# A change to a kernel

A Trainium2 kernel in raw Bass. Each change is traced through the code before it is run; then its result is given, and at the end why.

## The inputs

From the reference program:

~~~python
D_MODEL = 2048
BATCH = 1
SEQ = 512
DEPTH = 1
DEC_BATCH = 1
DEC_SEQ = 32
PAST_LEN = 256
CHUNK = 64
N_META = 16
MIX_WIDTH = D_MODEL
HEAD_DIM = 128
ATTN_WIDTH = MIX_WIDTH // 2
CONV_WIDTH = MIX_WIDTH - ATTN_WIDTH
N_HEADS = ATTN_WIDTH // HEAD_DIM
CONV_GROUP = 128
CONV_K = 3
D_FF = ((8 * D_MODEL // 3 + 255) // 256) * 256
IN_WIDTH = 3 * ATTN_WIDTH + 3 * CONV_WIDTH
SPLITS = [ATTN_WIDTH, 2 * ATTN_WIDTH, 3 * ATTN_WIDTH, 3 * ATTN_WIDTH + CONV_WIDTH, 3 * ATTN_WIDTH + 2 * CONV_WIDTH]
Q_BLOCK = 128
EPS = 1e-6
SB_SCALE = HEAD_DIM ** -0.5
kernel_name = "hymba_stickbreak_shortconv_stream_step"
_drawn_inputs = setup_inputs
def setup_inputs(seed: int = 0) -> dict:
    key = jax.random.key(seed)
    ks = jax.random.split(key, 20)
    f32 = jnp.float32
    def nrm(k, shape, scale):
        return jax.random.normal(k, shape, f32) * scale
    def gain(k, shape):
        return 1.0 + 0.05 * jax.random.normal(k, shape, f32)
    return {
        "x_prompt": nrm(ks[0], (BATCH, SEQ, D_MODEL), 1.0),
        "x_sample": nrm(ks[1], (DEC_BATCH, DEC_SEQ, D_MODEL), 1.0),
        "cache_k": nrm(ks[2], (DEPTH, DEC_BATCH, PAST_LEN, N_HEADS, HEAD_DIM), 1.0),
        "cache_v": nrm(ks[3], (DEPTH, DEC_BATCH, PAST_LEN, N_HEADS, HEAD_DIM), 1.0),
        "state_conv": nrm(ks[4], (DEPTH, DEC_BATCH, CONV_K - 1, CONV_WIDTH), 1.0),
        "meta": nrm(ks[5], (N_META, D_MODEL), 1.0),
        "w_in": nrm(ks[6], (DEPTH, D_MODEL, IN_WIDTH), D_MODEL ** -0.5),
        "w_out": nrm(ks[7], (DEPTH, MIX_WIDTH, D_MODEL), MIX_WIDTH ** -0.5),
        "conv_w": nrm(ks[8], (DEPTH, CONV_K, CONV_WIDTH), CONV_K ** -0.5),
        "g_pre_mix": gain(ks[9], (DEPTH, D_MODEL)),
        "g_post_mix": gain(ks[10], (DEPTH, D_MODEL)),
        "g_attn_out": gain(ks[11], (DEPTH, ATTN_WIDTH)),
        "g_conv_out": gain(ks[12], (DEPTH, CONV_WIDTH)),
        "g_pre_ffn": gain(ks[13], (DEPTH, D_MODEL)),
        "g_post_ffn": gain(ks[14], (DEPTH, D_MODEL)),
        "w_gate": nrm(ks[15], (DEPTH, D_MODEL, D_FF), D_MODEL ** -0.5),
        "w_up": nrm(ks[16], (DEPTH, D_MODEL, D_FF), D_MODEL ** -0.5),
        "w_down": nrm(ks[17], (DEPTH, D_FF, D_MODEL), D_FF ** -0.5),
    }
def setup_inputs(seed=0):
    import zlib
    import numpy as np
    out = dict(_drawn_inputs(seed))
    spreads = {}
    factors = {}
    for name, (base, spread) in spreads.items():
        noise = np.random.default_rng([zlib.crc32(name.encode()), seed]).standard_normal(out[name].shape)
        drawn = base * np.exp(spread * noise) if base else spread * noise
        out[name] = __import__('jax').numpy.asarray(drawn.astype(out[name].dtype))
    for name, factor in factors.items():
        out[name] = (out[name] * factor).astype(out[name].dtype)
    return out
~~~

## The kernel

This version passes the check below. Parts that the changes do not touch are left out, as marked.

~~~python
from contextlib import ExitStack
import concourse.bass as bass
from concourse import mybir
F32 = mybir.dt.float32
F32R = mybir.dt.float32r
ALU = mybir.AluOpType
ACT = mybir.ActivationFunctionType
P = 128
EPS = 1e-6
def build_layer(nc, x_prompt, x_sample, cache_k, cache_v, state_conv, meta, w_in, w_out, conv_w,
                g_pre_mix, g_post_mix, g_attn_out, g_conv_out, g_pre_ffn, g_post_ffn,
                w_gate, w_up, w_down,
                y_prompt, y_sample, new_k_prompt, new_v_prompt, new_conv_prompt,
                new_k_sample, new_v_sample, new_conv_sample, h_scratch):
    D = x_prompt.shape[2]
    SEQ = x_prompt.shape[1]
    NMETA = meta.shape[0]
    TP = NMETA + SEQ
    TS = x_sample.shape[1]
    T = TP + TS
    HALF = T // 2
    LATE = slice(NMETA, T)
    LHALF = (T - NMETA) // 2
    KC = D // P
    HEADS = cache_k.shape[3]
    GROUPS = conv_w.shape[2] // P
    PAST = cache_k.shape[2]
    DFF = w_gate.shape[2]
    TAIL = TP % P
    MAIN = TP - TAIL
    QB = MAIN // P
    SCALE = float(P) ** -0.5
    assert ((T - NMETA) % 4, QB, TAIL, TS, PAST, HEADS, GROUPS) == (0, 4, 16, 32, 2 * P, 8, 8)
    TK = 8
    LEAD = 3
    SLOTS = 4
    PAIR_T = 12
    IN_T = PAIR_T * (HEADS + GROUPS) // 2
    OUT_T = 2 * KC
    FB = 4
    NFB = DFF // P // FB
    FF_T = FB * 4 + KC // 2
    FF_CH = 2 * FB + KC
    CH_OUT = IN_T // 2
    CH_FF = CH_OUT + KC
    T_OUT = IN_T
    T_FF = IN_T + OUT_T
    B1, B3 = 512, 512 + 384
    B2 = 1024
    BT = B2 + 256
    BC = BT + QB * TAIL
    BTT = BC + 2 * TS
# ... lines 53 to 58 stand in the diff
    C_PREFFN, C_POSTFFN = 88, 104
    NCOL = 120
    with ExitStack() as ctx:
        def sb(name, shape, dt=F32):
            return ctx.enter_context(nc.sbuf_tensor(name, shape, dt))
        def sem(name):
            return ctx.enter_context(nc.semaphore(name))
        act_hi = sb("act_hi", [P, KC, T], F32R)
        act_lo = sb("act_lo", [P, KC, T], F32R)
# ... lines 68 to 77 left out
        buf_e = sb("buf_e", [P, T])
        ff_hi = sb("ff_hi", [P, FB, T], F32R)
        ff_lo = sb("ff_lo", [P, FB, T], F32R)
        ident = sb("ident", [P, P])
        neg1_r = sb("neg1", [P, P], F32R)
        neg1 = neg1_r[:, :].bitcast(F32)
        cols = sb("cols", [P, NCOL])
        eps = sb("eps", [P, 1])
        sq_sums = sb("sq_sums", [P, 2, QB + 1])
# ... lines 87 to 113 left out
        end = D + 4 * T + P
        squares_out = misc[:, end:end + D].rearrange("p (s n) -> p s n", s=2)
        assert end + D <= at
        squares = [buf_e[:, LATE], w_raw[:, RAW:RAW + T - NMETA]]
        y_tok = w_raw[:, 0:4 * (QB + 1) * P].rearrange("p (s j f) -> p s j f", s=4, j=5)
        ps = ctx.enter_context(nc.psum_tensor("ps", [P, 8, 512], F32))
        acc = [ps[:, 2 * s:2 * s + 2, 0:HALF] for s in range(2)]
        acc_late = [ps[:, 2 * s:2 * s + 2, 0:LHALF] for s in range(2)]
        def x_bank(c, j):
            n = P if j < QB else TAIL + TS
# ... lines 124 to 130 stand in the diff
        cols_turned = sem("cols_turned")
        cols_ready = sem("cols_ready")
        x_turned = sem("x_turned")
# ... lines 134 to 137 left out
        x_squared = sem("x_squared")
        x_summed = sem("x_summed")
        diag_ready = sem("diag_ready")
# ... lines 141 to 143 left out
        ms_ready = sem("ms_ready")
# ... lines 145 to 148 left out
        lo_ready = sem("lo_ready")
        first_used = sem("first_used")
        chunk_done = sem("chunk_done")
        chunk_copied = sem("chunk_copied")
# ... lines 153 to 161 left out
        ends_copied = sem("ends_copied")
# ... lines 163 to 181 left out
        n2_log = sem("n2_log")
# ... lines 183 to 197 left out
        f_split = sem("f_split")
# ... lines 199 to 208 left out
        def tile_no(phase, k):
            per, r, first = phase
# ... lines 211 to 213 left out
        def loads_of(phase, k):
            per, r, first = phase
            return r * (per // 2) + (first + k) // 2 + 1
        def tile_used(phase, k):
            per, r, first = phase
# ... lines 219 to 241 left out
        def round_weights(phase, k):
            t = tile_no(phase, k)
            nc.scalar.wait_ge(w_loaded[k % 2], 16 * loads_of(phase, k))
            if not known(t) or t >= SLOTS:
                nc.scalar.wait_ge(*tile_used(phase, k - SLOTS))
            nc.scalar.copy(w_hi[:, k % SLOTS, :], raw_slot(k)).then_inc(hi_ready, 1)
        def rest_of_weights(phase, k):
            t = tile_no(phase, k)
            nc.vector.wait_ge(hi_ready, t + 1)
            nc.vector.tensor_tensor(w_lo[:, k % SLOTS, :], raw_slot(k),
                                    w_hi[:, k % SLOTS, :].bitcast(F32),
                                    ALU.subtract).then_inc(lo_ready, 1)
        def multiply(slot, nk, width, col, x_hi, x_lo, x_at, out, ks, first, last):
            half = out.shape[2]
            token = T - 2 * half
            hi = w_hi[:, slot, :].rearrange("p (k n) -> p k n", k=nk)
            lo = w_lo[:, slot, :].rearrange("p (k n) -> p k n", k=nk)
            for k in ks:
                for w, x, begins, ends in ((hi, x_hi, first and k == 0, False), (hi, x_lo, False, False),
                                           (lo, x_hi, False, last and k == nk - 1)):
                    for h in range(2):
                        mm = nc.tensor.matmul(out[:, h, :], w[:, k, col:col + width],
                                              x[:, x_at + k, token + h * half:token + (h + 1) * half],
                                              start=begins, stop=ends)
            return mm
# ... lines 267 to 271 left out
        AW = HEADS * P
        h_scr = h_scratch
        @block.sync
# ... lines 275 to 281 stand in the diff
                    sp.dma_start(x_tok[j][:, f], xp[j * P - NMETA:(j + 1) * P - NMETA, f])\
                      .then_inc(x_loaded[j][h], 16)
                sp.dma_start(x_tok[QB][0:TAIL, f], xp[SEQ - TAIL:SEQ, f]).then_inc(x_loaded[QB][h], 16)
                sp.dma_start(x_tok[QB][TAIL:TAIL + TS, f], x_sample[0][:, f]).then_inc(x_loaded[QB][h], 16)
            def load(phase, k, src):
                t = tile_no(phase, k)
                if not known(t) or t >= 2:
                    sp.wait_ge(lo_ready, t - 1)
                dst = raw_slot(k).rearrange("p (k n) -> p k n", k=src.shape[-2])
                sp.dma_start(dst, src).then_inc(w_loaded[k % 2], 16)
            def load_pair(p, bases):
                phase = (PAIR_T, p, 0)
                q = 2 * (p if bases[0] < 3 * AW else p - HEADS // 2)
                for k in range(PAIR_T):
                    u, c, half = k // 6, k % 6 // 2, k % 2
                    load(phase, k, w_in_v[:, TK * half:TK * (half + 1), :]
# ... lines 298 to 300 left out
            CONV_COLS = (3 * AW, 3 * AW + GROUPS * P, 3 * AW + 2 * GROUPS * P)
            phase0 = (PAIR_T, 0, 0)
            def load_first(k):
# ... lines 304 to 312 stand in the diff
                sp.wait_ge(h_left, c + 1)
                sp.wait_ge(h_right, c + 1)
                sp.dma_start(h_scr[:, c, :], h_ring[:, c % 4, :]).then_inc(h_stored[c % 4], 16)
            for k in range(4, PAIR_T):
                load_first(k)
            with sp.Fori(0, HEADS // 2 - 1) as r:
# ... lines 319 to 328 left out
            sp.wait_ge(mixed, HEADS + GROUPS)
            sp.wait_ge(conv_stored, 32)
            sp.wait_ge(k_stored, 48 * HEADS)
            for j in range(2):
                sp.wait_ge(v_stored[j], 48 * HEADS // 2)
# ... lines 334 to 338 left out
            with sp.Fori(0, NFB) as b:
                phase = (FF_T, b, T_FF)
# ... lines 341 to 355 left out
        def _(pe):
# ... lines 357 to 359 left out
            def chunk(phase, k, no, points, x_wait=None):
                if not known(no) or no >= 2:
                    pe.wait_ge(chunk_copied, no - 1)
                out = (acc if phase[0] == PAIR_T else acc_late)[(k // 2) % 2]
                for half in range(2):
                    pe.wait_ge(lo_ready, tile_no(phase, k + half) + 1)
                    for part in range(2):
                        for kk in halves_of_tile[part]:
                            if x_wait is not None:
                                pe.wait_ge(*x_wait(TK * half + kk))
                            mm = multiply((k + half) % SLOTS, TK, P, 0, *acts, TK * half, out, [kk],
                                          half == 0, half == 1)
                        if part == 0:
                            points[2 * half]()
                    mm.then_inc((first_used, chunk_done)[half], 1)
                    points[2 * half + 1]()
# ... lines 376 to 380 left out
            for c in range(KC + 2):
                if c < KC:
                    if c >= 3:
                        pe.wait_ge(h_left, c - 2)
                        pe.wait_ge(h_right, c - 2)
# ... lines 386 to 393 stand in the diff
                if c >= 2:
                    k = c - 2
                    if k % TK == 0:
                        pe.wait_ge(lo_ready, k // TK + 1)
                    pe.wait_ge(x_ready, k + 1)
                    mm = multiply(k // TK, TK, P, 0, act_hi, act_lo, k // TK * TK, acc[0], [k % TK],
                                  k < TK, k >= TK)
                    if k % TK == TK - 1:
# ... lines 402 to 414 stand in the diff
                    if part:
                        pe.wait_ge(sq_made, KC * r)
                    for h, bank in enumerate((bank_a, bank_b)):
                        mm = nc.tensor.matmul(bank[:, 0:LHALF], neg1[:, :], x[:, h * LHALF:(h + 1) * LHALF],
                                              start=part == 0, stop=part == 1)
                mm.then_inc(ms_ready, 1)
            def into(out, w, x, start=False):
                return nc.tensor.matmul(out, w, x, start=start, stop=True, skip_group_check=True)
            def scores(a):
                pe.wait_ge(chunk_copied, 3 * a + 3)
# ... lines 425 to 441 left out
            def exponents(a):
# ... lines 443 to 454 left out
                for j in range(1, QB):
                    n = MAIN - j * P
                    for i in range(j):
                        end = key_block_at[i] % 512 + MAIN - i * P
# ... lines 459 to 488 left out
            def norm_ends(n, bank=None):
                if bank is None:
                    pe.wait_ge(n1_log, n + 1)
                    bank = bank_d
                into(bank[:, 256:256 + T - MAIN], neg1[:, :], buf_e[:, MAIN:T], start=True)\
                    .then_inc(n2_ready, 1)
            def turn_cache(i, *bank_free):
                pe.wait_ge(kc_loaded, 16 * (i + 1))
                pe.wait_ge(*bank_free)
                for j in range(2):
                    mm = turn(bank_d[:, j * P:(j + 1) * P], kc_tok[:, j, :], P)
                mm.then_inc(kc_turned, 1)
            def turn_main(src, done, copied, bank_free):
                pe.wait_ge(*copied)
                pe.wait_ge(*bank_free)
                for j in range(QB):
                    mm = turn(bank_d[:, j * P:(j + 1) * P], src[:, j * P:(j + 1) * P], P)
                mm.then_inc(done, 1)
            def turn_ends(i):
                pe.wait_ge(k_copied, i + 1)
                for j, src in enumerate((vT, kT)):
                    turn(bank_d[0:TAIL, j * P:(j + 1) * P], src[:, MAIN:TP], P)
                    mm = turn(bank_d[0:TS, (2 + j) * P:(3 + j) * P], src[:, TP:T], P)
                mm.then_inc(ends_turned, 1)
            def walk(p, u, i, at_point, begin=0):
                for c in range(begin, 3):
                    points = [at_point.get(4 * c + m, lambda: None) for m in range(1, 5)]
                    chunk((PAIR_T, p, 0), 6 * u + 2 * c, 3 * i + c, points)
            def head(p, u, i, has_attention, has_norm):
                a, n = i - 1, i - 2
                def after_first_tile():
                    if has_attention:
# ... lines 521 to 538 stand in the diff
                    at_point[9] = lambda: attend(a, (u + 1) % 2, (v_copied, i + 1))
# ... lines 540 to 546 stand in the diff
                if first_pair and u == 0:
                    def after_first_tile():
                        scores(last)
                        norm_main(last - 1, ends_copied, HEADS)
                    at_point = {1: lambda: turn_ends(last), 2: after_first_tile,
                                4: lambda: norm_ends(last - 1), 7: lambda: exponents(last),
                                9: lambda: attend(last, last % 2, (n2_log, last))}
                else:
                    at_point = {6: lambda: norm_main(i - 1, n2_log, i - 1), 8: lambda: norm_ends(i - 1)}
# ... lines 556 to 569 left out
            no_points = [lambda: None] * 4
            def last_norm_and_rows():
                norm_main(HEADS + GROUPS - 1, n2_log, HEADS + GROUPS - 1)
                norm_ends(HEADS + GROUPS - 1, bank_c)
                pe.wait_ge(u_ends, GROUPS)
# ... lines 575 to 607 stand in the diff
                    for o in range(2):
                        no = ch + 2 * FB + 2 * m + o
                        pe.wait_ge(chunk_copied, no - 1)
                        for kk in range(FB):
                            if m == 0 and o == 0:
                                pe.wait_ge(ff_ready, b * FB + kk + 1)
                            mm = multiply(k % SLOTS, FB, P, o * P, *hidden, 0, acc_late[o], [kk],
                                          True, True)
                        mm.then_inc(chunk_done, 1)
# ... lines 617 to 620 left out
            for c in range(KC):
# ... lines 622 to 625 left out
                for j in range(QB + 1):
                    n = P if j < QB else TS
                    at_t = NMETA + j * P
                    mm = turn(ps[0:n, 2 * s + j // 3, (j % 3) * P:(j % 3 + 1) * P],
                              resid[:, c, at_t:at_t + n], P)
                mm.then_inc(y_turned, 1)
        @block.scalar
        def _(act):
            A = nc.scalar.activation
# ... lines 635 to 643 left out
            def store_head(prompt, sample, i, src, done):
                act.dma_start(prompt[bass.ds(i, 1), 0:MAIN, :].rearrange("h (j p) d -> p (h j) d", p=P),
                              src[:, 0:QB, :]).then_inc(done, 16)
                act.dma_start(prompt[bass.ds(i, 1), MAIN:TP, :].rearrange("h p d -> p (h d)"),
                              src[0:TAIL, QB, :]).then_inc(done, 16)
                act.dma_start(sample[bass.ds(i, 1), :, :].rearrange("h p d -> p (h d)"),
                              src[0:TS, QB + 1, :]).then_inc(done, 16)
            def make_rstd(r):
                A(sq_sums[:, 1, r:r + 1], eps[:, 0:1], ACT.Ln)
                act.wait_ge(ms_ready, r + 1)
                out = rstd[:, LATE if r else slice(0, T)]
                if r:
                    A(out.rearrange("p (h t) -> p h t", h=2), ps[:, 4:6, 0:LHALF], ACT.Ln,
                      scale=-1.0 / D, bias=eps[:, 0:1]).then_inc(ms_log, 1)
                else:
                    A(out[:, 0:MAIN], bank_a[:, 0:MAIN], ACT.Ln, scale=-1.0 / D, bias=eps[:, 0:1])
                    A(out[:, MAIN:T], bank_b[:, 0:T - MAIN], ACT.Ln, scale=-1.0 / D, bias=eps[:, 0:1])\
                        .then_inc(ms_log, 1)
                act.wait_ge(ms_log, r + 1)
                A(out, out, ACT.Exp, scale=-0.5).then_inc(rstd_ready, 1)
# ... lines 664 to 667 left out
            def norm_finish(n, bank=bank_d):
                act.wait_ge(n2_ready, n + 1)
                A(buf_e[:, MAIN:T], bank[:, 256:256 + T - MAIN], ACT.Ln, scale=-1.0 / P, bias=eps[:, 0:1])\
                    .then_inc(n2_log, 1)
                act.wait_ge(n2_log, n + 1)
                A(buf_e[:, :], buf_e[:, :], ACT.Exp, scale=-0.5).then_inc(norm_ready, 1)
# ... lines 674 to 681 left out
            def soft_finish(a):
                act.wait_ge(abs_ready, a + 1)
                A(soft, soft, ACT.Exp, scale=-1.0).then_inc(exp_ready, 1)
                act.wait_ge(exp_ready, a + 1)
                A(soft, soft, ACT.Ln, bias=1.0).then_inc(log_ready, 1)
            def softplus_high(a):
                act.wait_ge(sp_ready, a + 1)
                A(sp_hi, relu, ACT.Copy).then_inc(sp_hi_ready, 1)
# ... lines 690 to 694 left out
            def square_mix(src, n, ready):
# ... lines 696 to 698 left out
                A(buf_e[:, :], src, ACT.Square).then_inc(sq_ready, 1)
            def square_row(src, r, c, par):
# ... lines 701 to 705 left out
                A(out, src, ACT.Square).then_inc(sq_made, 1)
# ... lines 707 to 710 left out
                rows = rows.rearrange("a (g p) -> (a g) p", p=P)
                act.dma_start(col_rows[at_col:at_col + rows.shape[0], :], rows).then_inc(cols_loaded, 16)
# ... lines 713 to 728 stand in the diff
                    act.wait_ge(h_stored[c % 4], 16 * (c // 4))
                    act.wait_ge(x_ready, c - 3)
# ... lines 731 to 736 stand in the diff
                    copy_right(c + 1)
                if c == 0:
                    act.wait_ge(cols_ready, 1)
                act.wait_ge(h_left, c + 1)
# ... lines 741 to 753 stand in the diff
                            act.wait_ge(kc_turned, i)
                        load_cache(kc_v, i, kc_tok, kc_loaded)
                        if has_norm:
                            norm_log_main(n)
                        if has_attention:
                            soft_begin(a)
                    if s == 1:
                        if not has_attention:
                            make_rstd(0)
# ... lines 763 to 774 stand in the diff
                        if has_attention:
                            square_mix(buf_g[:, :], a, (o_copied, a + 1))
                            act.wait_ge(o_ready, i)
                        load_cache(vc_v, i, vc, vc_loaded)
# ... lines 779 to 784 stand in the diff
                            norm_log_main(last - 1)
# ... lines 786 to 797 stand in the diff
                            square_mix(buf_g[:, :], last, (o_copied, HEADS))
                        continue
                    if first_pair and s == 0:
                        norm_log_main(last)
                    if s == 1:
                        if first_pair:
# ... lines 804 to 811 left out
            with act.Fori(1, HEADS // 2) as p:
                for u in range(2):
                    head(p, u, 2 * p + u, True, True)
            for u in range(2):
                group(HEADS // 2, u, HEADS + u, first_pair=True)
# ... lines 817 to 838 stand in the diff
               .then_inc(conv_stored, 16)
            act.dma_start(new_conv_sample[0, 0].rearrange("a (g p) -> (a g) p", p=P),
                          rows[2 * GROUPS:4 * GROUPS, :]).then_inc(conv_stored, 16)
            def out_round(q, k_from):
                for k in range(4):
                    if k >= k_from:
                        round_weights((4, q, T_OUT), k + LEAD)
                    if k % 2:
                        c = 2 * q + k // 2
                        act.wait_ge(chunk_done, c + CH_OUT + 1)
                        square_row(acc_late[k // 2], 1, c, k // 2)
            act.wait_ge(mixed, end)
# ... lines 851 to 854 left out
            act.wait_ge(chunk_done, CH_FF)
            for c in range(KC):
                act.wait_ge(*h2_made(c))
# ... lines 858 to 871 stand in the diff
                        if first and f == 0:
                            act.wait_ge(gate_scaled, 1)
                        else:
                            act.wait_ge(chunk_copied, ch + 2 * f + 1)
                        A(buf_e[:, LATE], buf_g[:, LATE], ACT.Exp, scale=-1.0).then_inc(e_neg, 1)
                    if f < FB and k % 4 == 3:
                        act.wait_ge(chunk_copied, ch + 2 * f + 2)
                        nc.scalar.copy(ff_hi[:, f, LATE], buf_g[:, LATE]).then_inc(ff_hi_ready, 1)
                    if last and f >= FB:
                        for c in (2 * (k - 4 * FB), 2 * (k - 4 * FB) + 1):
                            act.wait_ge(chunk_copied, ch + 2 * FB + c + 1)
# ... lines 883 to 898 left out
        def _(dve):
            V = nc.vector
# ... lines 901 to 904 left out
            def copy_chunk(no, par, out, scale=None):
                dve.wait_ge(chunk_done, no + 1)
                if scale is None:
                    ins = V.tensor_tensor(in_halves(out[:, 0:T]), acc[par], in_halves(rstd[:, :]), ALU.mult)
                else:
                    ins = V.scalar_tensor_tensor(out=in_halves(out[:, 0:T]), in0=acc[par], scalar=scale,
# ... lines 911 to 923 left out
            def softplus(a):
                dve.wait_ge(log_ready, a + 1)
                V.tensor_tensor(relu, relu, soft, ALU.add).then_inc(sp_made, 1)
# ... lines 927 to 933 left out
            def conv(g):
                dve.wait_ge(u_ends, g + 1)
                taps = [column(g + C_CONVW + GROUPS * j) for j in range(3)]
                for j in range(3):
                    if j:
                        dve.wait_ge(conv_step, 4 * g + j)
                    for to, n, at_u in ((0, TP, 0), (TP, TS, TP + 2)):
                        x = uext[:, at_u + j:at_u + j + n]
                        if j == 0:
                            last = V.tensor_scalar(vT[:, to:to + n], x, taps[0], None, ALU.mult)
                        else:
                            last = V.scalar_tensor_tensor(out=vT[:, to:to + n], in0=x, scalar=taps[j],
                                                          in1=vT[:, to:to + n], op0=ALU.mult, op1=ALU.add)
                    last.then_inc(conv_step, 1)
                dve.wait_ge(conv_step, 4 * g + 3)
                V.tensor_tensor(vT[:, 0:T], vT[:, 0:T], qT[:, 0:T], ALU.mult).then_inc(conv_step, 1)
            def conv_input(no, par, g):
                dve.wait_ge(chunk_done, no + 1)
# ... lines 952 to 954 left out
                V.tensor_tensor(uext[:, 4 + TP:4 + T], acc[par][:, 1, TP - HALF:HALF], kT[:, TP:T],
                                ALU.mult).then_inc(chunk_copied, 1)
                state = cols[:, C_STATE:C_STATE + 2 * GROUPS].rearrange("p (a g) -> p a g", a=2)
                V.tensor_copy(uext[:, 2 + TP:4 + TP].unsqueeze(2), state[:, :, bass.ds(g, 1)])
                dve.wait_ge(chunk_copied, no + 1)
                V.tensor_copy(ulast[:, 0:2, bass.ds(g, 1)], uext[:, TP:2 + TP].unsqueeze(2))
                V.tensor_copy(ulast[:, 2:4, bass.ds(g, 1)], uext[:, 2 + T:4 + T].unsqueeze(2))\
                    .then_inc(u_ends, 1)
            V.memset(eps[:, :], EPS)
# ... lines 964 to 977 stand in the diff
                    copy_left(c + 1)
                dve.wait_ge(x_hi_ready, c + 1)
                V.scalar_tensor_tensor(out=act_lo[:, c, :], in0=h_ring[:, s, :], scalar=column(C_PREMIX + c),
                                       in1=act_hi[:, c, :].bitcast(F32), op0=ALU.mult,
# ... lines 982 to 1020 stand in the diff
                            dve.wait_ge(v_stored[u], 48 * p)
                        V.tensor_copy(vtok[:, u, 0:QB, :], bank_d.rearrange("p (j d) -> p j d", d=P))\
                            .then_inc(v_copied, 1)
                        if has_attention:
# ... lines 1025 to 1036 left out
            def group(p, u, i, first_pair=False):
                last, g, no = HEADS - 1, i - HEADS, 3 * i
                begins = first_pair and u == 0
                for s in range(6):
                    rest_of_weights((PAIR_T, p, 0), 6 * u + s + LEAD)
                    if s == 0:
                        if begins:
                            ends(last, last % 2)
                        else:
                            conv(g - 1)
                    if s == 1:
                        if not begins:
# ... lines 1049 to 1056 stand in the diff
                        softplus_rest(last)
                    if s == 3:
                        copy_chunk(no + 1, (3 * u + 1) % 2, kT)
                        dve.wait_ge(chunk_copied, no + 2)
                        V.tensor_tensor(kT[:, 0:T], kT[:, 0:T], rstd[:, :], ALU.mult).then_inc(c_scaled, 1)
# ... lines 1062 to 1073 left out
            for u in range(2):
                group(HEADS // 2, u, HEADS + u, first_pair=True)
            with dve.Fori(HEADS // 2 + 1, (HEADS + GROUPS) // 2) as p:
                for u in range(2):
                    group(p, u, 2 * p + u)
            def mix_rest(c):
# ... lines 1080 to 1093 stand in the diff
                for k in range(4):
                    if k >= k_from:
                        rest_of_weights((4, q, T_OUT), k + LEAD)
                    if k % 2:
# ... lines 1098 to 1100 left out
                        V.tensor_scalar(in_halves(out), acc_late[k // 2], column(c + C_POSTMIX), None,
                                        ALU.mult).then_inc(chunk_copied, 1)
# ... lines 1103 to 1111 left out
            for c in range(-2, KC):
                if c + 2 < KC:
                    V.tensor_tensor(wide_c[:, c + 2, LATE], wide_c[:, c + 2, LATE], rstd[:, LATE], ALU.mult)\
                        .then_inc(scaled, 1)
                if 0 <= c + 1 < KC and h2_adder(c + 1) == 0:
                    add_to_stream(c + 1, scaled, h2_ready)
                if c >= 0:
                    dve.wait_ge(f_hi, c + 1)
# ... lines 1120 to 1133 stand in the diff
                        if k % 4 == 1:
                            dve.wait_ge(chunk_done, ch + 2 * f + 1)
                            if first and f == 0:
                                V.tensor_copy(in_halves(wide_c[:, 0, LATE]), acc_late[0])\
                                    .then_inc(chunk_copied, 1)
                                dve.wait_ge(chunk_copied, ch + 1)
# ... lines 1140 to 1142 left out
                            else:
                                dve.wait_ge(ff_ready, b * FB + f)
                                V.tensor_tensor(in_halves(gate), acc_late[0], in_halves(one_over_rms),
                                                ALU.mult).then_inc(chunk_copied, 1)
                        step = b * 4 * FB + 4 * f
                        if k % 4 == 2:
                            dve.wait_ge(e_neg, b * FB + f + 1)
                            V.tensor_scalar(sigmoid, sigmoid, 1.0, None, ALU.add).then_inc(ff_step, 1)
# ... lines 1151 to 1153 left out
                            V.tensor_tensor(gate, gate, sigmoid, ALU.mult).then_inc(ff_step, 1)
# ... lines 1155 to 1164 left out
                    else:
                        for o in range(2):
# ... lines 1167 to 1169 left out
                            ins = V.tensor_copy(y, acc_late[o]) if first else V.tensor_tensor(y, acc_late[o], y, ALU.add)
# ... lines 1171 to 1183 left out
        def add_square(pool, r, c):
            total, square = buf_g[:, LATE], squares[c % 2]
            pool.wait_ge(sq_made, KC * (r - 1) + c + 1)
            if c == 0:
                ins = nc.gpsimd.tensor_copy(total, square)
            else:
                pool.wait_ge(sq_added, (KC - 1) * (r - 1) + c)
                ins = nc.gpsimd.tensor_tensor(total, total, square, ALU.add)
            ins.then_inc(sq_added, 1)
        @block.gpsimd
        def _(pool):
# ... lines 1195 to 1239 left out
def kernel(**inputs):
# ... lines 1241 to 1248 left out
    _, seq, d = inputs["x_prompt"].shape
    _, ts, _ = inputs["x_sample"].shape
    tp = inputs["meta"].shape[0] + seq
    depth, _, _, heads, hd = inputs["cache_k"].shape
# ... lines 1253 to 1261 left out
~~~

## The check

Each version is built for the chip and then run in the instruction-level simulator with its race detector on. The run must end, and the outputs must be finite and agree with the reference within bounds. A version can fail by a data race, a semaphore race, a deadlock, NaN or inf, wrong values, a read of memory that it has not written, or a refusal by the build. The simulator fills memory that was never written with NaN and refuses most reads of bytes that still belong to an earlier tile. The race detector takes semaphore waits and drains, with what follows from them, as order. Queue order serves between TensorE's matmuls and transposes, except in the row-tile case below; on another engine it does not order a compute instruction's write after an earlier compute instruction's read, whatever the distance. It also counts as data races, when nothing orders them, two engines on one PSUM bank and 32-partition quadrant, reads included; two matmuls from different row tiles of one tiling mode into one bank and quadrant; and two Pool instructions in which different Q7 cores both read or both write the same 16 partitions, the cores being counted from each operand's start partition. A wait on an engine's compute instruction covers its earlier compute instructions. Most reads of SBUF or PSUM bytes last written under another tensor's name are refused, padding included.

## Change 1, to the kernel above

~~~diff
--- before.py
+++ after.py
@@ -53,6 +53,7 @@
     BNN = BTT + TAIL
     ZW = BNN + TS
     key_block_at = [0, B1, B2, B3]
+    x_parts = [0, KC // 4, KC // 2, KC]
     C_STATE, C_CONVW = 0, 16
     C_PREMIX, C_POSTMIX = 40, 56
     C_ATTN, C_CONV = 72, 80
@@ -124,7 +125,7 @@
             return ps[:, 2 + 2 * (c % 3) + j // 3, (j % 3) * P:(j % 3) * P + n]
         bank_a, bank_b, bank_c, bank_d = (ps[:, 4 + j, :] for j in range(4))
         score_banks = [bank_a, bank_b, bank_c]
-        x_loaded = [[sem(f"x_loaded{j}_{h}") for h in range(2)] for j in range(QB + 1)]
+        x_loaded = [[sem(f"x_loaded{j}_{h}") for h in range(3)] for j in range(QB + 1)]
         cols_loaded = sem("cols_loaded")
         const_ready = sem("const_ready")
         pool_step = sem("pool_step")
@@ -275,7 +276,7 @@
         def _(sp):
             xp = x_prompt[0]
             def load_x(h):
-                f = slice(h * D // 2, (h + 1) * D // 2)
+                f = slice(x_parts[h] * P, x_parts[h + 1] * P)
                 sp.dma_start(x_tok[0][0:NMETA, f], meta[:, f]).then_inc(x_loaded[0][h], 16)
                 sp.dma_start(x_tok[0][NMETA:P, f], xp[0:P - NMETA, f]).then_inc(x_loaded[0][h], 16)
                 for j in range(1, QB):
@@ -304,9 +305,11 @@
                 u, c, half = k // 6, k % 6 // 2, k % 2
                 load(phase0, k, w_in_v[:, TK * half:TK * (half + 1),
                                        HEAD_COLS[c] + u * P:HEAD_COLS[c] + (u + 1) * P])
-            for h in range(2):
-                load_x(h)
-                load_first(h)
+            load_x(0)
+            load_first(0)
+            load_x(1)
+            load_x(2)
+            load_first(1)
             for c in range(KC):
                 if c in (8, 12):
                     load_first(c // 4)
@@ -386,8 +389,8 @@
                     if c == 2:
                         pe.wait_ge(cols_ready, 1)
                     for j in range(QB + 1):
-                        if c in (0, KC // 2):
-                            pe.wait_ge(x_loaded[j][c * 2 // KC], 32 if j in (0, QB) else 16)
+                        if c in x_parts:
+                            pe.wait_ge(x_loaded[j][x_parts.index(c)], 32 if j in (0, QB) else 16)
                         n = P if j < QB else TAIL + TS
                         mm = turn(x_bank(c, j), x_tok[j][0:n, c * P:(c + 1) * P], n)
                     mm.then_inc(x_turned, 1)
@@ -402,13 +405,14 @@
                         mm.then_inc((first_used, chunk_done)[k // TK], 1)
             pe.wait_ge(h_left, KC)
             pe.wait_ge(h_right, KC)
-            pe.wait_ge(diag_ready, 1)
-            for j in range(QB + 1):
-                n = P if j < QB else TAIL + TS
-                mm = nc.tensor.matmul((bank_a, bank_b)[j // 4][:, j % 4 * P:j % 4 * P + n], neg1[0:n, :],
-                                      buf_e[0:n, j * P:j * P + n], start=j % 4 == 0, stop=True,
-                                      skip_group_check=True)
-            mm.then_inc(ms_ready, 1)
+            def input_sums():
+                pe.wait_ge(diag_ready, 1)
+                for j in range(QB + 1):
+                    n = P if j < QB else TAIL + TS
+                    mm = nc.tensor.matmul((bank_a, bank_b)[j // 4][:, j % 4 * P:j % 4 * P + n], neg1[0:n, :],
+                                          buf_e[0:n, j * P:j * P + n], start=j % 4 == 0, stop=True,
+                                          skip_group_check=True)
+                mm.then_inc(ms_ready, 1)
             def row_sums(r):
                 pe.wait_ge(sq_added, (KC - 1) * r)
                 for part, x in enumerate((buf_g[:, LATE], squares[(KC - 1) % 2])):
@@ -521,18 +525,20 @@
                         scores(a)
                     if has_norm:
                         norm_main(n, ends_copied, i)
-                def after_v():
-                    if has_norm:
-                        norm_ends(n)
-                        pe.wait_ge(n2_log, n + 1)
-                    turn_cache(i, *((ends_copied, i) if has_attention else (cols_ready, 1)))
+                def after_half_of_k():
+                    if not has_attention:
+                        input_sums()
+                    turn_cache(i, *((n2_log, n + 1) if has_norm else (ends_copied, i) if has_attention
+                                    else (cols_ready, 1)))
                 at_point = {
                     2: after_first_tile,
-                    4: after_v,
+                    5: after_half_of_k,
                     6: lambda: turn_main(vT, v_turned, (chunk_copied, 3 * i + 1), (kc_copied, i + 1)),
                     11: lambda: turn_main(kT, k_turned, (chunk_copied, 3 * i + 2),
                                           (o_copied, i) if has_attention else (v_copied, i + 1)),
                 }
+                if has_norm:
+                    at_point[4] = lambda: norm_ends(n)
                 if has_attention:
                     at_point[1] = lambda: turn_ends(a)
                     at_point[7] = lambda: exponents(a)
@@ -540,7 +546,6 @@
                 if not known(i) or i > 0:
                     walk(p, u, i, at_point)
                 else:
-                    after_v()
                     walk(p, u, i, at_point, begin=1)
             def group(p, u, i, first_pair=False):
                 last = HEADS - 1
@@ -575,33 +580,36 @@
                 turn(bank_a[0:4 * GROUPS, 0:P], ulast_f, P).then_inc(ulast_turned, 1)
             def mix_chunk(c):
                 return mix_split[c // TK], c % TK + 1
-            for c in range(2):
-                chunk((4, 0, T_OUT), 2 * c, CH_OUT + c,
-                      [lambda: None, last_norm_and_rows] + no_points[2:] if c == 0 else no_points,
-                      mix_chunk if c == 0 else None)
+            def two_chunks(tile0, x_wait, lag, between):
+                for c in range(KC + lag):
+                    for j, k in ((0, c), (1, c - lag)):
+                        if not 0 <= k < KC:
+                            continue
+                        if k % TK == 0:
+                            pe.wait_ge(lo_ready, tile0 + 2 * j + k // TK + 1)
+                        if j == 0:
+                            pe.wait_ge(*x_wait(c))
+                        mm = multiply(2 * j + k // TK, TK, P, 0, act_hi, act_lo, k // TK * TK, acc_late[j],
+                                      [k % TK], k < TK, k >= TK)
+                        if k % TK == TK - 1:
+                            mm.then_inc((first_used, chunk_done)[k // TK], 1)
+                    if c in between:
+                        between[c]()
+            pe.wait_ge(chunk_copied, CH_OUT)
+            two_chunks(T_OUT, mix_chunk, 2, {4: last_norm_and_rows})
             with pe.Fori(1, KC // 2) as q:
                 for c in range(2):
                     chunk((4, q, T_OUT), 2 * c, 2 * q + CH_OUT + c, no_points)
             row_sums(1)
-            def first_pair():
-                pe.wait_ge(chunk_copied, CH_FF)
-                for c in range(KC):
-                    if c % TK == 0:
-                        pe.wait_ge(lo_ready, T_FF + 3 + c // TK)
-                    pe.wait_ge(f_split, c + 1)
-                    for j in range(2):
-                        mm = multiply(2 * j + c // TK, TK, P, 0, act_hi, act_lo, c // TK * TK, acc_late[j],
-                                      [c % TK], c < TK, c >= TK)
-                        if c % TK == TK - 1:
-                            mm.then_inc((first_used, chunk_done)[c // TK], 1)
-                row_sums(2)
             def ffn_block(b, first):
                 phase = (FF_T, b, T_FF)
                 ch = b * FF_CH + CH_FF
                 if first:
-                    first_pair()
+                    pe.wait_ge(chunk_copied, CH_FF)
+                    two_chunks(T_FF, lambda c: (f_split, c + 1), 1, {})
                 for j in range(2 if first else 0, 2 * FB):
-                    chunk(phase, 2 * j, ch + j, no_points)
+                    chunk(phase, 2 * j, ch + j,
+                          [lambda: row_sums(2)] + no_points[1:] if first and j == 2 else no_points)
                 for m in range(KC // 2):
                     k = 4 * FB + m
                     pe.wait_ge(lo_ready, tile_no(phase, k) + 1)
@@ -713,16 +721,14 @@
             def square_x(h, j):
                 n = P if j < QB else TAIL + TS
                 k = (QB + 1) * h + j
-                act.wait_ge(x_loaded[j][h], 32 if j in (0, QB) else 16)
+                for part in ((0, 1), (2,))[h]:
+                    act.wait_ge(x_loaded[j][part], 32 if j in (0, QB) else 16)
                 if k >= 2:
                     act.wait_ge(x_squared, k - 1)
                 A(squares_out[0:n, k % 2, :],
                   x_tok[j][0:n, h * D // 2:(h + 1) * D // 2], ACT.Square,
                   accum_out=sq_sums[0:n, h, j:j + 1]).then_inc(x_squared, 1)
             act.wait_ge(const_ready, 4)
-            for j in range(QB + 1):
-                square_x(0, j)
-            round_weights((PAIR_T, 0, 0), 0)
             def copy_right(c):
                 act.wait_ge(x_turned, c + 1)
                 if c >= 4:
@@ -731,6 +737,7 @@
                 A(h_ring[:, c % 4, 3 * P:T], ps[:, 3 + 2 * (c % 3), 0:T - 3 * P], ACT.Copy)\
                     .then_inc(h_right, 1)
             copy_right(0)
+            round_weights((PAIR_T, 0, 0), 0)
             for c in range(KC):
                 s = c % 4
                 if c + 1 < KC:
@@ -741,13 +748,19 @@
                 act.wait_ge(h_right, c + 1)
                 A(act_hi[:, c, :], h_ring[:, s, :], ACT.Copy, scale=cols[:, C_PREMIX + c:C_PREMIX + c + 1])\
                     .then_inc(x_hi_ready, 1)
-                if 1 <= c <= QB + 1:
-                    square_x(1, c - 1)
+                if c % 2:
+                    square_x(c // 2 // (QB + 1), c // 2 % (QB + 1))
                 if c in (6, 12):
                     round_weights((PAIR_T, 0, 0), c // 6)
+            for j in range(KC // 2 - QB - 1, QB + 1):
+                square_x(1, j)
             def head(p, u, i, has_attention, has_norm):
                 a, n = i - 1, i - 2
                 for s in range(6):
+                    if s == 1 and has_attention:
+                        soft_finish(a)
+                    if s == 2 and has_attention:
+                        softplus_high(a)
                     round_weights((PAIR_T, p, 0), 6 * u + s + LEAD)
                     if s == 0:
                         if has_attention:
@@ -763,12 +776,9 @@
                         if has_norm:
                             norm_finish(n)
                         if has_attention:
-                            soft_finish(a)
                             act.wait_ge(ends_copied, a + 1)
                             store_head(kp, ks, a, ktok, k_stored)
                             store_head(vp, vs, a, vtok[:, (u + 1) % 2], v_stored[(u + 1) % 2])
-                    if s == 2 and has_attention:
-                        softplus_high(a)
                     if s == 3 and has_attention:
                         weights_of(a)
                     if s == 4:
@@ -779,6 +789,10 @@
             def group(p, u, i, first_pair=False):
                 last = HEADS - 1
                 for s in range(6):
+                    if s == 1 and first_pair and u == 0:
+                        soft_finish(last)
+                    if s == 2 and first_pair and u == 0:
+                        softplus_high(last)
                     round_weights((PAIR_T, p, 0), 6 * u + s + LEAD)
                     if first_pair and u == 0:
                         if s == 0:
@@ -786,12 +800,9 @@
                             soft_begin(last)
                         if s == 1:
                             norm_finish(last - 1)
-                            soft_finish(last)
                             act.wait_ge(ends_copied, HEADS)
                             store_head(kp, ks, last, ktok, k_stored)
                             store_head(vp, vs, last, vtok[:, last % 2], v_stored[last % 2])
-                        if s == 2:
-                            softplus_high(last)
                         if s == 3:
                             weights_of(last)
                         if s == 4:
@@ -817,22 +828,23 @@
             with act.Fori(HEADS // 2 + 1, (HEADS + GROUPS) // 2) as p:
                 for u in range(2):
                     group(p, u, 2 * p + u)
+            end = HEADS + GROUPS
             def mix_high(c):
+                act.wait_ge((first_used, chunk_done)[c // TK], 3 * end)
                 act.wait_ge(mixed, c + 1)
                 nc.scalar.copy(act_hi[:, c, LATE], wide_c[:, c, LATE]).then_inc(mix_hi, 1)
-            end = HEADS + GROUPS
-            act.wait_ge(chunk_done, 3 * end)
-            for c in range(6):
+            for c in range(TK):
                 mix_high(c)
             round_weights((4, 0, T_OUT), LEAD)
+            for c in range(TK, 10):
+                mix_high(c)
             square_mix(vT[:, 0:T], end - 1, (conv_step, 4 * GROUPS))
-            for c in range(6, 12):
+            for c in range(10, KC - 1):
                 mix_high(c)
             norm_log_main(end - 1)
             norm_finish(end - 1, bank_c)
             round_weights((4, 0, T_OUT), LEAD + 1)
-            for c in range(12, KC):
-                mix_high(c)
+            mix_high(KC - 1)
             act.wait_ge(ulast_copied, 1)
             rows = relu[0:4 * GROUPS, 0:P]
             act.dma_start(new_conv_prompt[0, 0].rearrange("a (g p) -> (a g) p", p=P), rows[0:2 * GROUPS, :])\
@@ -858,14 +870,14 @@
                 A(act_hi[:, c, LATE], resid[:, c, LATE], ACT.Copy,
                   scale=cols[:, c + C_PREFFN:c + C_PREFFN + 1]).then_inc(f_hi, 1)
                 square_row(resid[:, c, LATE], 2, c, c % 2)
-                if c == 3:
-                    round_weights((FF_T, 0, T_FF), LEAD)
+                if c in (3, 11, 15):
+                    round_weights((FF_T, 0, T_FF), LEAD + (3, 11, 15).index(c))
             make_rstd(2)
             def ffn_block(b, first, last):
                 phase = (FF_T, b, T_FF)
                 ch = b * FF_CH + CH_FF
                 for k in range(FF_T):
-                    if not (first and k == 0) and not (last and k + LEAD >= FF_T):
+                    if not (first and k < 3) and not (last and k + LEAD >= FF_T):
                         round_weights(phase, k + LEAD)
                     f = k // 4
                     if f < FB and k % 4 == 1:
@@ -964,14 +976,14 @@
             V.memset(sq_sums[:, :, :], 0.0).then_inc(const_ready, 1)
             dve.wait_ge(cols_turned, 1)
             V.tensor_copy(cols[:, :], bank_d[:, 0:NCOL]).then_inc(cols_ready, 1)
-            rest_of_weights((PAIR_T, 0, 0), 0)
-            dve.wait_ge(cols_ready, 1)
             def copy_left(c):
                 dve.wait_ge(x_turned, c + 1)
                 if c >= 4:
                     dve.wait_ge(h_stored[c % 4], 16 * (c // 4))
                 V.tensor_copy(h_ring[:, c % 4, 0:3 * P], ps[:, 2 + 2 * (c % 3), 0:3 * P]).then_inc(h_left, 1)
             copy_left(0)
+            rest_of_weights((PAIR_T, 0, 0), 0)
+            dve.wait_ge(cols_ready, 1)
             for c in range(KC):
                 s = c % 4
                 if c + 1 < KC:
@@ -982,39 +994,41 @@
                                        op1=ALU.subtract).then_inc(x_ready, 1)
                 if c in (6, 12):
                     rest_of_weights((PAIR_T, 0, 0), c // 6)
-                if c == 10:
-                    dve.wait_ge(x_squared, 2 * (QB + 1))
-                    V.tensor_tensor(sq_sums[:, 0, :], sq_sums[:, 0, :], sq_sums[:, 1, :], ALU.add)\
-                        .then_inc(x_summed, 1)
-                    dve.wait_ge(x_summed, 1)
-                    for j in range(QB + 1):
-                        n = P if j < QB else TAIL + TS
-                        ins = V.tensor_scalar(buf_e[0:n, j * P:j * P + n], ident[0:n, 0:n],
-                                              sq_sums[0:n, 0, j:j + 1], None, ALU.mult)
-                    ins.then_inc(diag_ready, 1)
             dve.wait_ge(h_right, KC)
             dve.wait_ge(h_left, KC)
             V.memset(bank_c[:, BTT - B2:ZW - B2], 0.0).then_inc(bank_c_clear, 1)
             for j in range(4):
                 dve.wait_ge(h_stored[j], 16 * (KC // 4))
             V.memset(uext[:, 0:2], 0.0)
+            def diagonals():
+                dve.wait_ge(x_squared, 2 * (QB + 1))
+                V.tensor_tensor(sq_sums[:, 0, :], sq_sums[:, 0, :], sq_sums[:, 1, :], ALU.add)\
+                    .then_inc(x_summed, 1)
+                dve.wait_ge(x_summed, 1)
+                for j in range(QB + 1):
+                    n = P if j < QB else TAIL + TS
+                    ins = V.tensor_scalar(buf_e[0:n, j * P:j * P + n], ident[0:n, 0:n],
+                                          sq_sums[0:n, 0, j:j + 1], None, ALU.mult)
+                ins.then_inc(diag_ready, 1)
             def head(p, u, i, has_attention, has_norm):
                 a, n = i - 1, i - 2
                 no = 3 * i
                 for s in range(6):
                     rest_of_weights((PAIR_T, p, 0), 6 * u + s + LEAD)
+                    if s == 0 and not has_attention:
+                        diagonals()
                     if s == 0 and has_attention:
                         ends(a, (u + 1) % 2)
                     if s == 1:
                         if not has_attention:
                             dve.wait_ge(rstd_ready, 1)
                         copy_chunk(no, (3 * u) % 2, vT)
+                        if has_attention:
+                            softplus(a)
                         dve.wait_ge(kc_turned, i + 1)
                         V.tensor_copy(kcT, bank_d[:, 0:2 * P]).then_inc(kc_copied, 1)
                         if has_norm:
                             mix(n, buf_g[:, :], n + C_ATTN)
-                        if has_attention:
-                            softplus(a)
                     if s == 2:
                         dve.wait_ge(v_turned, i + 1)
                         if has_norm:
@@ -1049,8 +1063,8 @@
                             dve.wait_ge(conv_step, 4 * g)
                         copy_chunk(no, (3 * u) % 2, qT)
                         if begins:
+                            softplus(last)
                             mix(last - 1, buf_g[:, :], C_ATTN + last - 1)
-                            softplus(last)
                         elif first_pair:
                             mix(last, buf_g[:, :], C_ATTN + last)
                     if s == 2 and begins:
@@ -1080,14 +1094,13 @@
                 dve.wait_ge(mix_hi, c + 1)
                 V.tensor_tensor(act_lo[:, c, LATE], wide_c[:, c, LATE], act_hi[:, c, LATE].bitcast(F32),
                                 ALU.subtract).then_inc(mix_split[1], 1)
+            conv(GROUPS - 1)
             rest_of_weights((4, 0, T_OUT), LEAD)
-            conv(GROUPS - 1)
-            for c in range(TK, 12):
+            for c in range(TK, KC - 1):
                 mix_rest(c)
             rest_of_weights((4, 0, T_OUT), LEAD + 1)
             mix(HEADS + GROUPS - 1, vT[:, 0:T], C_CONV + GROUPS - 1)
-            for c in range(12, KC):
-                mix_rest(c)
+            mix_rest(KC - 1)
             dve.wait_ge(ulast_turned, 1)
             V.tensor_copy(relu[0:4 * GROUPS, 0:P], bank_a[0:4 * GROUPS, 0:P]).then_inc(ulast_copied, 1)
             def out_round(q, k_from):
@@ -1120,14 +1133,14 @@
                     V.scalar_tensor_tensor(out=act_lo[:, c, LATE], in0=resid[:, c, LATE],
                                            scalar=column(c + C_PREFFN), in1=act_hi[:, c, LATE].bitcast(F32),
                                            op0=ALU.mult, op1=ALU.subtract).then_inc(f_split, 1)
-                if c == 4:
-                    rest_of_weights((FF_T, 0, T_FF), LEAD)
+                if c in (4, 12, 15):
+                    rest_of_weights((FF_T, 0, T_FF), LEAD + (4, 12, 15).index(c))
             gate, sigmoid, one_over_rms = buf_g[:, LATE], buf_e[:, LATE], rstd[:, LATE]
             def ffn_block(b, first, last):
                 phase = (FF_T, b, T_FF)
                 ch = b * FF_CH + CH_FF
                 for k in range(FF_T):
-                    if not (first and k == 0) and not (last and k + LEAD >= FF_T):
+                    if not (first and k < 3) and not (last and k + LEAD >= FF_T):
                         rest_of_weights(phase, k + LEAD)
                     f = k // 4
                     if f < FB:
~~~

### Trace

1. Hunks in order.
 - `x_parts = [0, 4, 8, 16]`; `x_loaded` gets 3 semaphores per row block; `load_x` slices columns by part.
 - SP order becomes load_x(0), load_first(0), load_x(1), load_x(2), load_first(1).
 - PE waits `x_loaded` at c in x_parts.
 - The input row sums (banks 4, 5, `buf_e`, `ms_ready`) become `input_sums`, called at point 5 of head 0 with `turn_cache`; `norm_ends` stays at point 4.
 - `two_chunks` interleaves two chunks over `acc_late[0]` and `acc_late[1]`; `row_sums(2)` moves into chunk j == 2.
 - ACT: `square_x` waits parts, moves to odd c plus a tail; weight rounding moves; `soft_finish` and `softplus_high` move ahead of rounding; `mix_high` gets a split wait; FFN rounding happens at c 3, 11, 15.
 - DVE: copy_left(0) moves first; `diagonals` (`sq_sums`, `buf_e`, `x_summed`, `diag_ready`) moves from c == 10 into head 0, s == 0; `softplus`, `conv` and `mix_rest` are reordered; FFN residues move to c 4, 12, 15.

2. Input parts. Part 0 covers columns 0:512, part 1 512:1024, part 2 1024:2048. PE at c = 0, 4, 8 waits index 0, 1, 2; c = 16 never occurs. `square_x(0, j)` reads 0:1024 and waits parts 0 and 1; `square_x(1, j)` reads 1024:2048 and waits part 2. Blocks 0 and QB get two DMAs, hence 32. Closed.

3. Number of squares. For odd c, c // 2 runs 0..7: (0,0)..(0,4), then (1,0), (1,1), (1,2). The tail `range(16 // 2 - 4 - 1, 5)` gives j = 3, 4. Ten increments of `x_squared`, k = 0..9 in order, and each k >= 2 waits k - 1, so the two `squares_out` slots are safe. Closed.

4. Could head 0 deadlock? PE finishes chunk 0 without `diag_ready`. It enters chunk 1 (k = 2), needing `lo_ready` 3, which DVE gives at c == 12. Point 5 is 4*1 + 1, inside `begin=1`. DVE rounds off tile 3, then `diagonals` waits `x_squared` 10, which ACT reaches after its loop. `diag_ready` releases `input_sums`, and `ms_ready` releases ACT. No cycle. Banks 4 and 5 were freed by the `h_left`/`h_right` KC waits. Closed for progress.

5. Who else touches `sq_sums`? DVE in `diagonals`:
 `V.tensor_tensor(sq_sums[:, 0, :], sq_sums[:, 0, :], sq_sums[:, 1, :], ALU.add)`
reads columns 0..4 of half 1. ACT in `make_rstd(r)` starts with
 `A(sq_sums[:, 1, r:r + 1], eps[:, 0:1], ACT.Ln)`
and only afterwards `act.wait_ge(ms_ready, r + 1)`. For r = 0 it writes `sq_sums[:, 1, 0:1]`, the sum of squares of block 0, second half. Is that write ordered after the DVE read?
 Before the change, the read stood at c == 10, ahead of that engine's later `x_ready` increments; ACT's `act.wait_ge(x_ready, c - 3)` in `copy_right` reaches 12 at c = 15, so the write came after it.
 After the change, the last such wait covers `x_ready` 12, inside the DVE loop, before `diagonals` is issued. The later ACT instructions are examined next.

6. ACT from the loop's end to the Ln, head 0:
 - `square_x(1, 3)` and `(1, 4)` wait `x_loaded` and `x_squared` only.
 - s == 0: `round_weights` k = 3 waits `w_loaded[1]`; t = 3 < SLOTS, so no tile wait. Its SP load waits `lo_ready` t - 1 = 2.
 - `load_cache(kc_v, 0, ...)`; the `kc_turned` wait is only for has_attention. The body of `load_cache` is left out, but it is a cache load with its own completion semaphore.
 - s == 1: `round_weights` k = 4 waits `w_loaded[0]`, whose load waits `lo_ready` 3 (DVE, c == 12), and the use of tile 0, signalled by PE at the end of its half of chunk 0. PE chunk 0 depends on `x_ready` 16 and `lo_ready` 2, all before `diagonals`.
 - `make_rstd(0)`: the Ln is issued at once.
 No printed wait needs a DVE instruction at or after the addition. `x_squared` 10 orders ACT's squares before DVE, not DVE before ACT. The first chain from `diagonals` to ACT is `diag_ready`, `input_sums`, `ms_ready`, and it is waited one line too late. The DVE read and the ACT write of `sq_sums[:, 1, 0]` are unordered. If the write lands first, the block's mean square takes ln(1e-6), near -13.8, in place of a sum near 1024.

7. Are r = 1 and 2 affected? They write columns 1 and 2 long after `ms_ready` 1. Closed.

8. `two_chunks`, output phase. At c = 0 PE waits `chunk_copied` 48, covering both accumulators. j = 0 ends tile 0 at c = 7 (`first_used` 49) and tile 1 at c = 15; j = 1 at c = 9 and 17. Each semaphore rises in chunk order. j = 1 uses k = c - 2, already waited by j = 0. Banks 0-1 and 2-3 are disjoint, so ACT's square of acc_late[0] does not meet PE in a bank. ACT's k = 4 rounding needs PE c = 7, which needs low parts 0..7; `mix_high` 0..7 precede it. At c = 4 `last_norm_and_rows` needs `square_mix(15)`, fed by `conv(7)`, which DVE now issues before its tile-3 residue. No cycle.

9. `mix_high(c)` for c < 8 waits `first_used` 48: first tiles read `act_hi[0:8]` only. For c >= 8 it waits `chunk_done` 48. Closed.

10. FFN. ACT's k = 4 rounding at c = 11 needs PE c = 7, thus `f_split` 8; k = 5 at c = 15 needs PE c = 15, thus `f_split` 16, which DVE increments before its own wait for `hi_ready`. `row_sums(2)` in chunk j = 2 needs `chunk_copied` CH_FF + 1, and DVE's plain copy of acc_late[0] gives that before any rstd. Later rounding starts at k = 3, tile 6. No gap or cycle.

11. ACT reorder of `soft_finish`: it waits `abs_ready`, and DVE's `softplus` precedes `kc_turned` in the new order; the producing lines are left out. This cannot undo step 6.

12. Weighing. Steps 2-4 and 8-10 close on their waits. Step 6 is met first, in head 0: moving `diagonals` later removed the only order before the table-warming Ln that uses `sq_sums[:, 1, 0:1]` as its dump. The race detector goes by waits, so it should report it on any schedule; wrong values would only be its consequence. The forecast is a data race between ACT's write and DVE's read of `sq_sums`.

Verdict before the run: it fails with a data race (chance of passing: 5 in 100).

### Result

The version failed with a data race.

~~~text
RaceCondition: Single-core race (core 0)
READ(sq_sums) without proper synchronization with prior op WRITE(sq_sums) which is Activation instruction #57, but this READ is only synchronized with Activation instructions through #54.
Prior Instruction I-6920 : ACT Activation out=[dt.float32@sq_sums_set+5:[[10, 128], [1, 1]]] in=[dt.float32@eps_set:[[1, 128], [1, 1]], 0, 1, 0] func=ActivationFunctionType.Ln 
Current Instruction I-8145 : DVE TensorTensor wait:S[x_squared]>=10 out=[dt.float32@sq_sums_set:[[10, 128], [1, 5]]] in=[dt.float32@sq_sums_set:[[10, 128], [1, 5]], dt.float32@sq_sums_set+5:[[10, 128], [1, 5]]] op=AluOpType.add  update:S[x_summed]++1
~~~

## Trying a fix

Step 6 found it: Activation #57 is the Ln of `make_rstd(0)` writing `sq_sums_set+5`, and I-8145 is the addition in `diagonals`, ordered only through Activation #54. The Ln must wait for `x_summed`, which that addition increments.

~~~diff
--- before.py
+++ after.py
@@ -658,4 +658,5 @@
                               src[0:TS, QB + 1, :]).then_inc(done, 16)
             def make_rstd(r):
+                act.wait_ge(x_summed, 1)
                 A(sq_sums[:, 1, r:r + 1], eps[:, 0:1], ACT.Ln)
                 act.wait_ge(ms_ready, r + 1)
~~~

`x_summed` 1 marks the completed read, so the Ln of r = 0 follows it; for r = 1 and 2 the wait is already met. No cycle arises: `diagonals` needs ACT's ten squares and its rounding of tile 3, both issued before `make_rstd(0)`. The Ln still precedes the wait for `ms_ready`. What remains is a fault hidden behind this one, chiefly in the reordered `soft_finish` and the squares' later reads, whose neighbours are left out; passing is likely. Chance of passing: 80 in 100.

The patched version passed the check.

The pass confirms that `x_summed` 1 in front of the Ln gives the missing order; no run was made on a chip. This cures the fault: the wait needs one DVE addition, not the diagonals or PE's sums, and is already met for r = 1 and 2. It holds the Ln back until that addition is done; the moves of change 1 stay. The hidden fault that the forecast feared did not show in this run.

## Why change 1 failed

The deciding rule, from the check, is that a read and a later write on two engines need a chain of waits: queue order on ACT and DVE gives none between them. Before the change several chains covered the pair, among them `x_ready` 12, awaited in `copy_right(15)`; `h_left` 13, signalled by `copy_left(12)`; and `lo_ready` 3, given by DVE at c == 12, through the load of tile 4 that ACT's rounding awaits before the Ln. The Trainium skill's architecture page calls unsynchronised engines on the same memory a real hazard, so a chip could lose block 0's second-half sum.

The trace in hindsight. The verdict before the run was right. Steps 5 and 6 decided it: they name the Ln, the addition, the bytes and the missing chain. One wording is too strong: step 12 says that the move removed "the only order", but `h_left` and `lo_ready` gave others, which step 5 also leaves out. The move put the read behind all of these signals, so the finding stands.

Recounted: ten squares, `x_ready` 12 at `copy_right(15)`, `chunk_copied` 48, `f_split` 8 and 16 all hold.

Step 6 rested partly on the left-out body of `load_cache`; the message settles that nothing there gave an order. Step 11 rested on the left-out producer of `abs_ready`. The patched version keeps the other moves, so its pass supports the closings of steps 2 to 4 and 8 to 11 in the simulator only, and together rather than one by one.

To carry over. When a read is moved later on one engine, find every other engine's later write to those bytes, including a throwaway activation output placed before its wait, and check that some wait in front of that write still follows the moved read.
